# A change to a kernel

A Trainium2 kernel in raw Bass. Each change is traced through the code before it is run; then its result is given, and at the end why.

## The inputs

From the reference program:

~~~python
D_MODEL = 1024
BATCH = 1
SEQ = 512
DEPTH = 1
D_MIX = D_MODEL
ATTN_HEAD_DIM = 64
ATTN_HEADS = (D_MIX // 2) // ATTN_HEAD_DIM
ATTN_KV_HEADS = 2
ATTN_WIDTH = ATTN_HEADS * ATTN_HEAD_DIM
ATTN_KV_WIDTH = ATTN_KV_HEADS * ATTN_HEAD_DIM
WINDOW = 128
BLOCK = 128
ROPE_THETA = 10000.0
GLA_HEADS = 4
GLA_WIDTH = D_MIX - ATTN_WIDTH
GLA_DV = GLA_WIDTH // GLA_HEADS
GLA_DK = GLA_DV // 2
GLA_QK_WIDTH = GLA_HEADS * GLA_DK
GLA_GATE_RANK = 16
GLA_GATE_TAU = 16.0
GLA_CHUNK = 64
D_FF = 2816
PLE_DIM = 256
EPS = 1e-6
IN_SIZES = (ATTN_WIDTH, ATTN_KV_WIDTH, ATTN_KV_WIDTH,
            GLA_QK_WIDTH, GLA_QK_WIDTH, GLA_WIDTH, GLA_GATE_RANK, GLA_WIDTH)
D_IN = sum(IN_SIZES)
DEPTH_2 = 2
CHUNK = 64
Q_BLOCK = 128
ROPE_THETA_2 = 500000.0
ROPE_FRACTION = 4
NORM_EPS = 1e-6
N_MIXERS = 2
DIFF_HEAD_DIM = 64
DIFF_HEADS = D_MODEL // (2 * DIFF_HEAD_DIM)
DIFF_V_DIM = 2 * DIFF_HEAD_DIM
DSA_HEAD_DIM = 64
DSA_HEADS = D_MODEL // DSA_HEAD_DIM
DSA_Q_RANK = D_MODEL // 4
def setup_inputs(seed=0):
    out = dict(first_inputs(seed))
    for name, value in second_inputs(seed + 1).items():
        if name != "x":
            out[name + "_2"] = value
    return out
def setup_inputs(seed=0):
    import zlib
    import numpy as np
    out = dict(_drawn_inputs(seed))
    spreads = {}
    factors = {'q_norm': 7.131,
     'k_norm': 6.378,
     'attn_sinks': 7.237,
     'gla_b_gate': 2.745,
     'ple_gate_norm': 4.716,
     'norm_mix_2': 2.681,
     'norm_mlp_2': 2.733,
     'diff_q_norm_2': 5.074,
     'diff_k_norm_2': 5.011,
     'diff_lam_k1_2': 6.801,
     'diff_subln_2': 4.07,
     'dsa_cq_norm_2': 7.723,
     'dsa_q_norm_2': 8.0,
     'dsa_k_norm_2': 8.0}
    for name, (base, spread) in spreads.items():
        noise = np.random.default_rng([zlib.crc32(name.encode()), seed]).standard_normal(out[name].shape)
        drawn = base * np.exp(spread * noise) if base else spread * noise
        out[name] = __import__('jax').numpy.asarray(drawn.astype(out[name].dtype))
    for name, factor in factors.items():
        out[name] = (out[name] * factor).astype(out[name].dtype)
    return out
~~~

## The kernel

This version passes the check below. Parts that the changes do not touch are left out, as marked.

~~~python
from contextlib import ExitStack
import math
import numpy as np
import concourse.bass as bass
from concourse import mybir
F32 = mybir.dt.float32
F32R = mybir.dt.float32r
BF16 = mybir.dt.bfloat16
I32 = mybir.dt.int32
U8 = mybir.dt.uint8
ALU = mybir.AluOpType
ACT = mybir.ActivationFunctionType
AX = mybir.AxisListType
P = 128
# ... lines 15 to 31 left out
PAIR_UNITS = [(g, n) for g in range(KT) for n in (3, 2, 1, 0)]
# ... lines 33 to 99 left out
def plan():
    at, n = {}, 0
    for name, groups, per in (("ffn1", GROUPS1, 2), ("mix", None, 10), ("wout1", None, 4), ("ffn2", GROUPS1, 2),
                              ("gate", None, 4), ("diff", None, 12), ("wout2", None, 4),
                              ("mlp0", GROUPS2, 1), ("dsa", None, 12), ("wout3", None, 4),
                              ("mlp1", GROUPS2, 1)):
        if groups is None:
            at[name] = n
            n += per
        else:
            for g, tiles in enumerate(groups):
                at[name, g, "up"] = n
                n += per * tiles // 2
                at[name, g, "down"] = n
                n += 4
                if name == "ffn2" and g == 0:
                    at["proj"] = n
                    n += 1
    at["end"] = n
    return at
def program(nc, io, out):
    at = plan()
    NB = at["end"]
    ctx = ExitStack()
    with ctx:
        def sb(name, shape, dt=F32):
            return ctx.enter_context(nc.sbuf_tensor(name, shape, dt))
        sems = {}
        def sem(name):
            if name not in sems:
                sems[name] = ctx.enter_context(nc.semaphore(name))
            return sems[name]
        x_res = sb("x_res", [P, KT, S])
        w_raw = sb("w_raw", [P, 2, KT * BC])
        w_hi = sb("w_hi", [P, 2, KT * BC], F32R)
        w_lo = sb("w_lo", [P, 2, KT * BC], F32R)
        base = nc.sbuf_base() if callable(nc.sbuf_base) else nc.sbuf_base
        region = sb("region", [P, 4 * KT + 4, S])
        region_at = base
        KB = KT * S * 4
        def alias(name, shape, dt, offset):
            return nc.alloc_sbuf_tensor_at(name, shape, dt, offset=region_at + offset)
        xg_hi = alias("xg_hi", [P, KT, S], F32R, 0)
        xg_lo = alias("xg_lo", [P, KT, S], F32R, KB)
        h_hi = alias("h_hi", [P, KT, S], F32R, 2 * KB)
        h_lo = alias("h_lo", [P, KT, S], F32R, 3 * KB)
        free_x = alias("free_x", [P, 2 * KT, S], F32, 0)
        free_h = alias("free_h", [P, 2 * KT, S], F32, 2 * KB)
        xg2_hi, xg2_lo, h2_hi, h2_lo, free_x2, free_h2 = h_hi, h_lo, xg_hi, xg_lo, free_h, free_x
        level = alias("level", [P, 8, P], U8, 2 * KB + 14 * S * 4)
        wgu = alias("wgu", [16, 256], F32, 2 * KB + 15 * S * 4)
        rstd = alias("rstd", [P, S], F32, 4 * KB)
        rstd_tok = sb("rstd_tok", [P, NT])
        buf_a = sb("buf_a", [P, 2, S])
        buf_b = sb("buf_b", [P, 2, S])
        buf_c = sb("buf_c", [P, 2, S])
        buf_d_at = nc.sbuf_base() if callable(nc.sbuf_base) else nc.sbuf_base
        buf_d = sb("buf_d", [P, 2, S])
        ssq = alias("ssq", [P, S], F32, 4 * KB + S * 4)
        sq = alias("sq", [P, 2, S], F32, 4 * KB + 2 * S * 4)
        rs_hi = alias("rs_hi", [P, S], F32R, 4 * KB + S * 4)
        rs_part = nc.alloc_sbuf_tensor_at("rs_part", [P, 2, P], F32R, offset=buf_d_at)
        rs_sq = sb("rs_sq", [P, P])
        cos_t = sb("cos_t", [P, S])
        sin_t = sb("sin_t", [P, S])
        arena_at = nc.sbuf_base() if callable(nc.sbuf_base) else nc.sbuf_base
        arena = sb("arena", [P, 10752])
        p_hi = nc.alloc_sbuf_tensor_at("p_hi", [P, 2, S], F32R, offset=arena_at + 9728 * 4)
        p_lo = nc.alloc_sbuf_tensor_at("p_lo", [P, 2, S], F32R, offset=arena_at)
        p_raw = arena[:, 0:1024].rearrange("p (k t) -> p k t", t=S)
        kmask = nc.alloc_sbuf_tensor_at("kmask", [P, NT - 1, 2 * S], BF16, offset=arena_at + 8192 * 4)
        gains = sb("gains", [P, G_ROWS])
        gcol = sb("gcol", [P, 8])
        ident = sb("ident", [P, P])
        ident_bf = sb("ident_bf", [P, P], BF16)
        sel = sb("sel", [P, 3, 46])
        spread = sb("spread", [P, KT * P], F32R)
        rot = sb("rot", [P, P])
        inv = sb("inv", [P, 2])
        mask_bf = sb("mask_bf", [P, 5 * P], BF16)
# ... lines 180 to 185 stand in the diff
        rs_q = sb("rs_q", [P, NT, 2 * KT])
        eps_s0 = rs_q[:].rearrange("p a b -> p (a b)").rearrange("p (h j t) -> p h j t", h=2, j=NT)
        eps_rest = sm[:, 78:79]
        sm0 = sb("sm0", [P, 6, 8])
        psum = ctx.enter_context(nc.psum_tensor("psum", [P, 8, S], F32))
        bank = [psum[:, i, :] for i in range(8)]
        TILES = {"gq": 5, "gla": 4, "dq": 8, "dk": 8, "sua": 4, "sub": 4, "cq": 2, "kx": 1, "sk": 8, "sq": 8}
        def use(name, kind, v=0):
            if name in ("a2", "a3"):
                per = {"_oc": KT, "_hi": 0}.get(kind, KT * NT)
                return sem("pairs" + kind), v + (per if name == "a3" else 0)
            users = {"_hi": ("gla", "sua", "sub", "cq"), "_rot": ("gq",), "_sin": ("gq",), "_cos": ("gq",),
                     "_out": ("gq", "gla", "sua", "sub", "cq")}.get(kind, tuple(TILES))
            each = {"_rms": lambda n: 1, "_rs": lambda n: 1, "_sq": lambda n: (TILES[n] + 1) // 2,
                    "_msq": lambda n: (TILES[n] + 1) // 2}.get(kind, TILES.get)
            return sem("norm" + kind), v + sum(each(n) for n in users[:users.index(name)])
        SHARED = ("sua", "sub")
        PACK = {"dq": 0, "dk": 2, "qi": 4, "kx": 5, "sq": 6, "sk": 8}
        def packed(r):
            return sem(f"rope_in{r % 2}"), 32 * (r // 2 + 1) - (16 if r % 2 and r >= PACK["kx"] else 0)
        def turned_back(r):
            return sem(f"rope_back{r % 2}"), 32 * (r // 2 + 1)
        def rows(w, k0, nk):
            return w[P * k0:P * (k0 + nk), :].rearrange("(k p) f -> p k f", p=P)
        def wait_lo(e, c, j=0):
            e.wait_ge(sem("lo_done"), 2 * j + (c + 1))
        def load(e, c, j, src, nk=KT, cols=BC):
            if c >= 2 or not isinstance(j, int):
                e.wait_ge(sem("lo_done"), 2 * j + (c - 1))
            dst = w_raw[:, c % 2, :].rearrange("p (k f) -> p k f", f=BC)[:, 0:nk, 0:cols]
            e.dma_start(dst, src).then_inc(sem(f"landed{c % 2}"), 16)
        def used(c):
            if c == at["dsa"] + 3:
                return 2 * 2 * BC
            return KT * BC
        def hi(e, c, j=0):
            if c >= NB:
                return
            e.wait_ge(sem(f"landed{c % 2}"), 16 * j + 16 * (c // 2 + 1))
            if c >= 2:
                e.wait_ge(sem("pe_blk"), 2 * j + (c - 1))
            n = used(c)
            e.activation(w_hi[:, c % 2, 0:n], w_raw[:, c % 2, 0:n], ACT.Copy).then_inc(sem("hi_done"), 1)
        def lo(e, c, j=0):
            if c >= NB:
                return
            e.wait_ge(sem("hi_done"), 2 * j + (c + 1))
            n = used(c)
            e.tensor_tensor(w_lo[:, c % 2, 0:n], w_raw[:, c % 2, 0:n], w_hi[:, c % 2, 0:n].bitcast(F32),
                            ALU.subtract).then_inc(sem("lo_done"), 1)
        def hi_first(e, c, h):
            e.wait_ge(sem(f"landed{c}") if h else sem(f"first{c}"), 16)
            cols = slice(h * KT * BC // 2, (h + 1) * KT * BC // 2)
            ins = e.activation(w_hi[:, c, cols], w_raw[:, c, cols], ACT.Copy)
            ins.then_inc(sem("hi_done") if h else sem("hi_first"), 1)
        def lo_first(e, c, h):
            e.wait_ge(sem("hi_done") if h else sem("hi_first"), c + 1)
            cols = slice(h * KT * BC // 2, (h + 1) * KT * BC // 2)
            ins = e.tensor_tensor(w_lo[:, c, cols], w_raw[:, c, cols], w_hi[:, c, cols].bitcast(F32), ALU.subtract)
            ins.then_inc(sem("lo_done") if h else sem("lo_first"), 1)
        def hi_part(e, c, q):
            if q == 0:
                e.wait_ge(sem(f"landed{c % 2}"), 16 * (c // 2 + 1))
                e.wait_ge(sem("pe_blk"), c - 1)
            cols = slice(q * 2 * BC, (q + 1) * 2 * BC)
            ins = e.activation(w_hi[:, c % 2, cols], w_raw[:, c % 2, cols], ACT.Copy)
            ins.then_inc(sem("hi_done") if q == 3 else sem("hi_part"), 1)
        def lo_part(e, c, q):
            if q == 3:
                e.wait_ge(sem("hi_done"), c + 1)
            else:
                e.wait_ge(sem("hi_part"), q + 1)
            cols = slice(q * 2 * BC, (q + 1) * 2 * BC)
            ins = e.tensor_tensor(w_lo[:, c % 2, cols], w_raw[:, c % 2, cols], w_hi[:, c % 2, cols].bitcast(F32),
                                  ALU.subtract)
            if q == 3:
                ins.then_inc(sem("lo_done"), 1)
        def probs3(u, cc, n):
            if u == 0:
                return free_h2[:, 8 + cc, P:(n + 2) * P]
# ... lines 266 to 326 left out
        widx = sm[:, 32:64].rearrange("p (n h) -> p n h", n=NT)
        no_sinks = sm[:, 88:96]
        top8 = sm[:, 80:88]
        GN = {
            "gq": dict(tiles=[(aq[:, t, :], t, t, gcol[:, 0:1]) for t in range(4)] + [(ak, 4, 4, gains[:, G_KN:G_KN + 1])],
                       pairs=[aq[:, 0:2, :], aq[:, 2:4, :], ak.unsqueeze(1)], sel=0),
            "dq": dict(tiles=[(q2[:, t, :], q2[:, t, :], t, gcol[:, 1:2]) for t in range(KT)], sel=0,
# ... lines 334 to 343 left out
            "sua": dict(tiles=[(q2[:, t, :], t, t, gcol[:, 3:4]) for t in range(4)], sel=1,
                        pairs=[q2[:, 2 * i:2 * i + 2, :] for i in range(2)]),
            "sub": dict(tiles=[(q2[:, 4 + t, :], 4 + t, t, gcol[:, 3:4]) for t in range(4)], sel=1,
# ... lines 347 to 531 left out
        def _(pe):
# ... lines 533 to 673 left out
            def setup(g):
# ... lines 675 to 679 left out
                mm(bank[6][:, 0:1], arena[:, 2048:2176], sm[:, 64:65])
                mm(bank[6][:, 1:2], arena[:, 2176:2304], sm[:, 64:65])
                mm(bank[6][:, 8:16], mean[0:8, :], sm[0:8, 66:74]).then_inc(sem("lam_mm"), 1)
# ... lines 683 to 909 left out
            def pairs_attention(name, dsa, early=False):
                units = MASK_UNITS if dsa else PAIR_UNITS
                def score_bank(u, cc):
                    return bank[2 * ((u + 1) % 2) + cc]
                def scores(u):
                    g, n = units[u]
                    w = (n + 1) * P
                    if u >= 2:
                        pe.wait_ge(*use(name, "_exp", u - 1))
# ... lines 919 to 939 left out
                def transposes(u):
                    g, n = units[u]
                    pe.wait_ge(*use(name, "_exp" if dsa else "_prob", u + 1))
# ... lines 943 to 1009 left out
                if not dsa:
                    pe.wait_ge(*use(name, "_exp", len(units)))
# ... lines 1012 to 1015 left out
            def first_pair(t):
                if t == 2:
                    pe.wait_ge(sem("evac"), c + 11)
                    pairs_attention("a2", False, early=True)
            tok_blk(c + 11, mid=lambda t: rope_turn(3) if t == 3 else None, a=xg(4), after=first_pair,
                    two_done=sem("v_two"))
            pairs_attention("a2", False)
# ... lines 1023 to 1029 left out
            pe.wait_ge(*use("a2", "_oc", 7))
# ... lines 1031 to 1198 left out
        def _(act):
# ... lines 1200 to 1254 left out
            def sqrt_table():
                a(sm[:, 70:71], eps[:], ACT.Sqrt)
# ... lines 1257 to 1285 left out
            def setup(g):
# ... lines 1287 to 1289 left out
                a(sm[:, 74:76], bank[6][:, 0:2], ACT.Exp).then_inc(sem("lam_exp"), 1)
                tables(0)
            act.wait_ge(sem("memsets"), 1)
            a(sm[:, 70:71], eps[:], ACT.Copy)
# ... lines 1294 to 1303 left out
            def a1_exp(u):
                so = 16 * (u % 2)
# ... lines 1306 to 1308 left out
                for i in range(4):
                    a(a1_p(u)[:, i // 2, (i % 2) * 256:(i % 2 + 1) * 256],
                      bank[a1_bank(u) + i // 2][:, (i % 2) * 256:(i % 2 + 1) * 256], ACT.Exp,
                      bias=sm[:, so + 4 + i:so + 5 + i], accum_out=sm[:, so + 8 + i:so + 9 + i])
                a(sm[:, so + 12:so + 16], sm[:, so + 12:so + 16], ACT.Exp).then_inc(sem("a1_exp"), 1)
# ... lines 1314 to 1445 left out
            def pairs_attention(name, dsa):
                units = MASK_UNITS if dsa else PAIR_UNITS
                def exp(u):
                    w, so = (units[u][1] + 1) * P, 8 * (u % (4 if dsa else 8))
# ... lines 1450 to 1452 left out
                    for cc in range(2):
                        g, n = units[u]
                        row = probs3(u, cc, n) if dsa else free_h2[:, 8 + cc, 0:w] if u == 0 else free_x2[:, 2 * (u % 3) + cc, 0:w]
                        last = a(row, bank[2 * ((u + 1) % 2) + cc][:, 0:w], ACT.Exp,
                                 scale=rs_q[:, n, 2 * g + cc:2 * g + cc + 1] if dsa else 1.0,
                                 bias=sm[:, so + cc:so + cc + 1],
                                 accum_out=sums3[:, u // NT % 2, 2 * (u % NT) + cc:2 * (u % NT) + cc + 1] if dsa else
                                 sm[:, so + 2 + cc:so + 3 + cc])
                    last.then_inc(use(name, "_exp")[0], 1)
# ... lines 1462 to 1513 left out
            pairs_attention("a2", False)
# ... lines 1515 to 1566 left out
            def uq_tile(t):
# ... lines 1568 to 1574 left out
                ins = a(q2[:, t, :], pair_bank(c + 7, t), ACT.Copy, scale=gcol[:, 2:3])
# ... lines 1576 to 1621 left out
        def _(dve):
            chain = [0]
            def link(ins):
                chain[0] += 1
                ins.then_inc(sem("dve_chain"), 1)
                dve.wait_ge(sem("dve_chain"), chain[0])
            def tt(o, x, y, op):
                return dve.tensor_tensor(o, x, y, op)
            def stt(o, x, s_, y, op0, op1):
                return dve.scalar_tensor_tensor(out=o, in0=x, scalar=s_, in1=y, op0=op0, op1=op1)
# ... lines 1632 to 1635 left out
            def fin(p, t):
                dve.wait_ge(sem("xg_hi_done"), 8 * p + t + 1)
                stt(xg(p)[1][:, t, :], x_res[:, t, :], ngain(p, t), xg(p)[0][:, t, :].bitcast(F32),
                    ALU.mult, ALU.subtract).then_inc(sem("xg_done"), 1)
            def stats(p):
                dve.wait_ge(sem("rms"), p + 1)
                link(dve.reciprocal(rstd[:], rstd[:]))
                if p in (1, 4, 6):
                    link(dve.reciprocal(rstd_tok[:], rstd_tok[:]))
# ... lines 1645 to 1655 left out
            def residual(c, i, scale, p_next):
# ... lines 1657 to 1659 left out
                for m in range(2):
                    t = 2 * i + m
                    last = stt(x_res[:, t, :], two(c + i, m), scale, x_res[:, t, :], ALU.mult, ALU.add)
# ... lines 1663 to 1672 left out
            def ffn(name, groups, p, gated, scale, p_next, between=None, before_down=None, in_down=None):
                hid_hi, hid_lo = hidden(p)
                stats(p)
                for g, tiles in enumerate(groups):
# ... lines 1677 to 1689 left out
                    def square_pair(j, first=False):
                        if first:
                            lo(dve, c + 2, j)
                        for s_ in range(2):
                            evac_scaled(c + s_, buf_b, j)
                            dve.wait_ge(sem("evac"), 2 * j + (c + s_ + 1))
                            stt(buf_d[:], buf_b[:], 0.0, buf_b[:], ALU.max, ALU.mult).then_inc(sem("hmul"), 1)
# ... lines 1697 to 1718 left out
            def rs_clear():
                link(dve.memset(rs_hi[:].bitcast(F32), 0.0))
            def gn_rsqrt(name):
                dve.wait_ge(*use(name, "_rms", 1))
                if name != "sua":
                    link(dve.reciprocal(rs_sq[:], rs_sq[:]))
# ... lines 1725 to 1728 left out
                else:
                    link(ins)
                link(tt(rs_part[:, 1, :], rs_sq[:], rs_part[:, 0, :].bitcast(F32), ALU.subtract))
# ... lines 1732 to 1736 left out
            def sua_seed():
                dve.wait_ge(*use("a2", "_ptc", 22))
                ts(sua_stat, sua_stat, eps_rest, None, ALU.add).then_inc(use("sua", "_rms")[0], 1)
                dve.wait_ge(*use("sua", "_rms", 1))
                link(ts(rs_sq[:].bitcast(I32), sua_stat.bitcast(I32), -0.5, 1597463007.0, ALU.mult, ALU.add))
            def sua_newton():
                t = buf_d[:, 1, 0:P]
                link(tt(t, rs_sq[:], rs_sq[:], ALU.mult))
                link(stt(t, t, -0.5, sua_stat, ALU.mult, ALU.mult))
                link(stt(rs_sq[:], t, 1.5, rs_sq[:], ALU.add, ALU.mult))
            def gn_scale(name, i):
# ... lines 1748 to 1752 left out
                else:
                    ins = stt(o, spread_bank(name, i), g, z, ALU.mult, ALU.mult)
# ... lines 1755 to 1797 left out
            def angles(k):
                dve.wait_ge(sem("pos_mm"), k + 1)
                ang, turns, r = buf_a[:, 0, :], buf_a[:, 1, :], buf_b[:, 0, :]
                link(ts(ang, bank[7], 1024.0, inv[:, k:k + 1], ALU.mult, ALU.mult))
                link(ts(turns, ang, 1 / TWO_PI, ROUND, ALU.mult, ALU.add))
                link(ts(turns, turns, -ROUND, None, ALU.add))
                left, src = TWO_PI, ang
                for _ in range(3):
                    part = few_bits(left)
                    link(stt(r, turns, -part, src, ALU.mult, ALU.add))
                    left, src = left - part, r
                link(stt(r, turns, -left, r, ALU.mult, ALU.add))
                link(ts(sin_t[:], r, 3.1415925, -3.1415925, ALU.min, ALU.max))
                link(stt(cos_t[:], sin_t[:], -1.0, sin_t[:], ALU.mult, ALU.max))
                ts(cos_t[:], cos_t[:], -1.0, math.pi / 2, ALU.mult, ALU.add).then_inc(sem("angles"), 1)
            def setup(g):
                if g == 1:
                    dve.wait_ge(sem("lam_exp"), 1)
                    link(ts(no_sinks, bank[6][:, 8:16], -1024.0, None, ALU.mult))
                    link(tt(gcol[:, 4:5], sm[:, 75:76], sm[:, 74:75], ALU.subtract))
                    link(ts(gcol[:, 4:5], gcol[:, 4:5], -LAM_INIT, None, ALU.add))
# ... lines 1819 to 1825 left out
                link(dve.tensor_copy(mask_bf[:], arena[:, 0:5 * P]))
                tt(sm[:, 64:65], gains[:, G_LQ:G_LQ + 1], gains[:, G_LK:G_LK + 1], ALU.mult)
                ts(sm[0:8, 66:74], ident[0:8, 0:8], gains[0:8, G_SINK:G_SINK + 1], None, ALU.mult).then_inc(sem("lam_prod"), 1)
# ... lines 1829 to 1840 left out
            def all_gains():
                for i, g in enumerate((G_QN, G_DQ, G_SQ)):
                    ts(gcol[:, i:i + 1], gains[:, g:g + 1], HD ** -0.5, None, ALU.mult)
                link(ts(gcol[:, 3:4], gains[:, G_SUB:G_SUB + 1], 1.0 - LAM_INIT, None, ALU.mult))
# ... lines 1845 to 1869 left out
            stt(buf_c[:], buf_a[:], -1.0, buf_a[:], ALU.mult, ALU.max).then_inc(sem("gate_abs"), 1)
# ... lines 1871 to 1873 left out
            link(tt(buf_b[:], buf_b[:], buf_c[:], ALU.subtract))
# ... lines 1875 to 1917 left out
            link(last)
# ... lines 1919 to 1926 left out
            def a1_max(h):
                so = 16 * (h % 2)
                dve.wait_ge(sem("a1_s"), h + 1)
                link(dve.tensor_reduce(sm[:, so:so + 4],
# ... lines 1931 to 1933 left out
                low = sm[:, so + 4:so + 8].rearrange("p (a b) -> p a b", b=2)
                link(stt(low, sm[:, so:so + 4].rearrange("p (a b) -> p a b", b=2), -1.0, sink, ALU.mult, ALU.min))
                tt(sm[:, so + 12:so + 16].rearrange("p (a b) -> p a b", b=2), low, sink, ALU.subtract).then_inc(sem("a1_m"), 1)
            def a1_norm(h):
                so = 16 * (h % 2)
                dve.wait_ge(sem("a1_exp"), h + 1)
                link(tt(sm[:, so + 8:so + 12], sm[:, so + 8:so + 12], sm[:, so + 12:so + 16], ALU.add))
                link(dve.reciprocal(sm[:, so + 8:so + 12], sm[:, so + 8:so + 12]))
                pv = a1_p(h).rearrange("p a (b k) -> p (a b) k", k=2 * P)
                tt(pv, pv, sm[:, so + 8:so + 12].unsqueeze(2).to_broadcast([P, 4, 2 * P]), ALU.mult).then_inc(sem("a1_prob"), 1)
# ... lines 1944 to 2000 left out
            for h in range(4):
# ... lines 2002 to 2004 left out
                stt(gla_o[:, h, :], bank[4 + h], gains[:, G_GLA:G_GLA + 1], gog[:, h, :], ALU.mult, ALU.mult).then_inc(sem("gla_oc"), 1)
            gn_split("gla", h_hi, h_lo)
            for i in range(4):
                residual(at["wout1"], i, 1.0, 2)
            def p_split():
                dve.wait_ge(sem("p_hi"), 1)
                dve.tensor_tensor(p_lo[:], p_raw, p_hi[:].bitcast(F32), ALU.subtract).then_inc(sem("p_lo"), 1)
            def embed(g):
                if g == 0:
                    lo(dve, at["proj"] + 2)
                    dve.wait_ge(sem("p_in"), 32)
                    dve.tensor_copy(pos_row, arena[0:1, 1024:1536].bitcast(I32)).then_inc(sem("pos_f32"), 1)
            def embed_down(g, i):
                if g != 1:
                    return
                if i == 0:
                    dve.wait_ge(sem("emb_rms"), 1)
                    link(dve.reciprocal(emb_rms, emb_rms))
                if i < 2:
                    for t in range(4 * i, 4 * i + 4):
                        last = stt(emb[:, t, :], emb[:, t, :], gains[:, G_PLE + t:G_PLE + t + 1], emb_rms, ALU.mult, ALU.mult)
                    link(last)
                if i == 2:
                    angles(1)
            ffn("ffn2", GROUPS1, 2, True, 0.5, 3, between=embed, before_down=p_split, in_down=embed_down)
            stats(3)
            c = at["gate"]
            for i in range(4):
                evac_scaled(c + i, buf_a)
                dve.wait_ge(sem("sig"), i + 1)
                ei, si = emb[:, 2 * i:2 * i + 2, :], sig[:, 2 * i:2 * i + 2, :]
                link(tt(ei, ei, si, ALU.mult))
                for t in (2 * i, 2 * i + 1):
                    tt(x_res[:, t, :], x_res[:, t, :], emb[:, t, :], ALU.add).then_inc(sem("ple_x"), 1)
                if i < 3:
                    lo(dve, c + 2 + i)
                for t in (2 * i, 2 * i + 1):
                    fin(4, t)
                if i == 3:
                    lo(dve, c + 2 + i)
            c = at["diff"]
            stats(4)
            rs_clear()
            for i in range(4):
                evac_scaled(c + i, q2[:, 2 * i:2 * i + 2, :])
                lo(dve, c + 2 + i)
            gn_rsqrt("dq")
            dve.wait_ge(sem("tables"), 2)
            for i in range(4):
                evac_scaled(c + 4 + i, k2[:, 2 * i:2 * i + 2, :])
                lo(dve, c + 6 + i)
                for t in (range(4), range(4, 8), (), ())[i]:
                    gn_scale("dq", t)
                if i in (1, 2):
                    rope(i - 1)
            gn_rsqrt("dk")
            link(dve.tensor_copy(eps_rest, eps[:]))
            for n in range(NT):
                dve.memset(sm[32 * n:32 * n + 8, 78:79], 0.0)
            for i in range(3):
                evac_tok(c + 8 + i, v2, i * BC)
                lo(dve, c + 10 + i)
                for t in (range(4), range(4, 8), ())[i]:
                    gn_scale("dk", t)
                if i == 1:
                    rope(2)
            def v_first(turn):
                dve.wait_ge(sem("v_two"), turn)
                for t in (0, 1):
                    last = ts(v2[:, t, 3 * BC:4 * BC], two(c + 11, 0)[:, t * BC:(t + 1) * BC], rstd_tok[:, t:t + 1], None, ALU.mult)
                last.then_inc(sem("v_rows"), 1)
            def pairs_attention(name, dsa, between=None, early=False):
                units = MASK_UNITS if dsa else PAIR_UNITS
                def smax(u):
                    g, n = units[u]
                    w, so, b = (n + 1) * P, 8 * (u % (4 if dsa else 8)), 2 * ((u + 1) % 2)
                    dve.wait_ge(*use(name, "_s", u + 1))
                    ins = dve.tensor_reduce(sm[:, so:so + 2], psum[:, b:b + 2, 0:w], AX.X, ALU.max, negate=True)
                    if dsa:
                        link(ins)
                        ins = tt(sm[:, so:so + 2], sm[:, so:so + 2], rs_q[:, n, 2 * g:2 * g + 2], ALU.mult)
# ... lines 2086 to 2094 stand in the diff
                        dve.wait_ge(*use(name, "_t", u - 1))
                    stt(d, p1, sm[:, so + 4:so + 5], p0, ALU.mult, ALU.add).then_inc(use(name, "_prob")[0], 1)
                    if u % NT == NT - 1:
                        g = u // NT
                        s0 = sm[:, 32 * (g % 2):32 * (g % 2) + 32].rearrange("p (j e) -> p j e", e=8)[:, :, 2:3].to_broadcast([P, NT, 2])
                        stt(eps_s0[:, g // 4, :, 2 * (g % 4):2 * (g % 4) + 2], s0, eps[:], s0, ALU.mult, ALU.mult).then_inc(sem("eps_s0"), 1)
                def recips(q):
                    dve.wait_ge(*use(name, "_exp", NT * q + 4))
                    dve.reciprocal(recip3[:, q % 2, :], sums3[:, q % 2, :]).then_inc(sem("a3_recip"), 1)
                def divide(q):
                    dve.wait_ge(*use(name, "_pv", NT * q + 4))
                    dve.wait_ge(sem("a3_rows"), q + 1)
                    if q >= 2:
                        dve.wait_ge(*use(name, "_oc", q - 1))
                    tt(buf_c[:, q % 2, :], bank[6], buf_d[:, q % 2, :], ALU.mult).then_inc(sem("a3_raw"), 1)
                def out_tile(g):
                    dve.wait_ge(*use(name, "_hi", g + 1))
                    n, g0 = 1 + g // 2, 4 * (g % 2)
                    part = slice(n * P, (n + 1) * P)
                    tt(h2_lo[:, g0:g0 + 4, part], buf_c[:, g % 2, :].rearrange("p (a q) -> p a q", q=P),
                       h2_hi[:, g0:g0 + 4, part].bitcast(F32), ALU.subtract).then_inc(use(name, "_oc")[0], 1)
                if early:
                    smax(0)
                    return
                if not dsa:
                    norm(0)
                    rope_add(3)
                smax(1)
                for u, (g, n) in enumerate(units):
                    if not dsa and u:
                        norm(u)
                    if dsa and u % NT == 2:
                        recips(u // NT)
                    if u + 2 < len(units):
                        smax(u + 2)
                    if dsa and u % NT == 0 and u:
                        divide(u // NT - 1)
                    if between:
                        between(u)
                    if dsa and u % NT == 1 and u > NT:
                        out_tile(u // NT - 1)
                if dsa:
                    divide(len(units) // NT - 1)
                    out_tile(len(units) // NT - 1)
            v_first(1)
            pairs_attention("a2", False, early=True)
            rope_sin(3)
            dve.wait_ge(sem("pe_blk"), c + 12)
            def in_a2(u):
                if u in (3, 5, 7, 9):
                    lo_part(dve, c + 13, u // 2 - 1)
                if u == 23:
                    sua_seed()
                if u in (24, 25, 26):
                    sua_newton()
                if u == 27:
                    gn_rsqrt("sua")
            pairs_attention("a2", False, between=in_a2)
            gn_split("sua", h2_hi, h2_lo, rsqrt=False)
            gn_split("sub", h2_hi, h2_lo)
            for i in range(4):
                residual(at["wout2"], i, 1.0, 5)
            ffn("mlp0", GROUPS2, 5, False, 1.0, 6)
            c = at["dsa"]
            stats(6)
            rs_clear()
            def halves(n, v):
                return v.rearrange("p (a k) -> p a k", a=2) if n == 3 else v
            def score_row(n):
                row = index_score[n]
                return (row, row[:, 1, P:2 * P]) if n == 3 else (row[:, 0:(n + 1) * P], row[:, n * P:(n + 1) * P])
            def index_sum(n, between=None):
                w = (n + 1) * P
                sc, last = score_row(n)
                for hh in range(8):
                    u = 8 * (n - 1) + hh
                    dve.wait_ge(sem("dot_relu"), u + 1)
                    if hh == 0:
                        ts(sc, halves(n, buf_c[:, u % 2, 0:w]), widx[:, n, 0:1], None, ALU.mult).then_inc(sem("dot_acc"), 1)
                    else:
                        dve.wait_ge(sem("dot_acc"), u)
                        stt(sc, halves(n, buf_c[:, u % 2, 0:w]), widx[:, n, hh:hh + 1], sc, ALU.mult, ALU.add).then_inc(sem("dot_acc"), 1)
# ... lines 2177 to 2179 left out
                link(tt(last, last, chunk_mask, ALU.add))
# ... lines 2181 to 2228 left out
            link(dve.tensor_copy(w_hi[:, (c + 8) % 2, KT * BC // 2:KT * BC], w_raw[:, (c + 8) % 2, KT * BC // 2:KT * BC]))
# ... lines 2230 to 2252 left out
            dve.reciprocal(rs_q[:], bank[4][:, P:2 * P].rearrange("p (n r) -> p n r", r=32)[:, :, 0:16]).then_inc(sem("rs_q"), 1)
            take(2, 2)
            def first_max(h):
# ... lines 2256 to 2259 left out
                link(dve.tensor_reduce(m, heads8(bank0(h)), AX.X, ALU.max, negate=True))
# ... lines 2261 to 2263 left out
            def first_norm(h):
                dve.wait_ge(sem("n0_exp"), h + 1)
                r = sm0[:, 3 * h + 2, :]
                link(dve.reciprocal(r, sm0[:, 3 * h + 1, :]))
                tt(heads8(p0[h]), heads8(p0[h]), r.unsqueeze(2).to_broadcast([P, 8, P]), ALU.mult).then_inc(sem("n0_prob"), 1)
            def first_lo(h):
                dve.wait_ge(sem("n0_hi"), h + 1)
                tt(h2_lo[:, 4 * h:4 * h + 4, 0:P], bank[6 + h].rearrange("p (a q) -> p a q", q=P),
                   h2_hi[:, 4 * h:4 * h + 4, 0:P].bitcast(F32), ALU.subtract).then_inc(sem("n0_oc"), 1)
            first_max(0)
            take(2, 2)
            first_norm(0)
            first_max(1)
            take(2, 4)
            first_norm(1)
            first_lo(0)
            take(2, 16)
            mask(2)
            take(3, 1)
            v_first(2)
            take(3, 1)
            pairs_attention("a3", True, early=True)
            take(3, 1)
            def top(u):
                if u == 1:
                    dve.wait_ge(sem("kmask_done"), 2)
                    first_lo(1)
                if u < 12:
                    take(3, 1)
                if u == 12:
                    take(3, 16)
                    mask(3)
            pairs_attention("a3", True, between=top)
            dve.wait_ge(sem(f"landed{(c + 15) % 2}"), 16 * ((c + 15) // 2 + 1))
            for i in range(4):
                residual(at["wout3"], i, 1.0, 7)
            ffn("mlp1", GROUPS2, 7, False, 1.0, None)
            for i, (src, m, cols) in enumerate(last_outs):
                dve.wait_ge(sem("out_mm"), i + 1)
                tt(x_res[:, KT - 2 + m, cols], src, x_res[:, KT - 2 + m, cols], ALU.add).then_inc(sem("out_sum"), 1)
        @block.gpsimd
        def _(pool):
            def add_squares(ready, done, r0, d0, dst):
                for t in range(1, KT):
                    pool.wait_ge(sem(ready), r0 + t + 1)
                    if t == 1:
                        ins = pool.tensor_tensor(dst, sq[:, 0, :], sq[:, 1, :], ALU.add)
                    else:
                        pool.wait_ge(sem(done), d0 + t - 1)
                        ins = pool.tensor_tensor(dst, dst, sq[:, t % 2, :], ALU.add)
                    ins.then_inc(sem(done), 1)
            def fin(p):
                add_squares("sq_done", "ssq_done", 8 * p, 7 * p, ssq[:])
            def gq_cos():
                for i in range(5):
                    pool.wait_ge(*use("gq", "_nrm", i + 1))
                    if i >= 2:
                        pool.wait_ge(*use("gq", "_out", i - 1))
                    pool.tensor_tensor(buf_c[:, i % 2, :], buf_a[:, i % 2, :], cos_t[:], ALU.mult).then_inc(use("gq", "_cos")[0], 1)
            def pack_cos(r):
                pool.wait_ge(sem("rope_rot"), r + 1)
                pool.tensor_tensor(buf_a[:, r % 2, :], buf_a[:, r % 2, :], cos_t[:], ALU.mult).then_inc(sem("rope_cos"), 1)
            def gla_q(q, q_raw, e):
                pool.wait_ge(sem("gla_e"), e)
                pool.tensor_tensor(q, q, q_raw, ALU.mult).then_inc(sem("gla_q"), 1)
            def level_q(l, e):
                gla_q(odd(ql[l], l), blocks(flat(gq), l)[:, :, 1, :], e)
            fin(0)
            fin(1)
            pool.wait_ge(sem("tables"), 1)
            gq_cos()
            gla_q(qx1, gq, 1)
            level_q(0, 2)
            gla_q(qx2, gq[:, :, 256:512], 3)
            level_q(1, 4)
            level_q(2, 5)
            gla_q(qx3, gq[:, :, 384:512], 7)
            level_q(5, 8)
            pool.wait_ge(sem("pe_blk"), at["mix"] + 10)
            pool.memset(free_x[:, 10:15, :], 0.0).then_inc(sem("gla_clear"), 1)
            for l, e in ((3, 9), (4, 10), (6, 11)):
                level_q(l, e)
            fin(2)
            add_squares("emb_sq", "emb_ssq", 0, 0, emb_sum)
            fin(3)
            fin(4)
# ... lines 2350 to 2355 stand in the diff
                pack_cos(r)
            def lo_parts(c):
                pool.wait_ge(sem("hi_done"), c + 1)
                pool.wait_ge(sem("lo_done"), c)
                pool.wait_ge(sem(f"landed{(c + 1) % 2}"), 16 * ((c + 1) // 2 + 1))
                for q in range(4):
                    part = slice(q * S, (q + 1) * S)
                    last = pool.tensor_tensor(w_lo[:, c % 2, part], w_raw[:, c % 2, part], w_hi[:, c % 2, part].bitcast(F32),
                                              ALU.subtract)
                last.then_inc(sem("lo_done"), 1)
            for b in range(10, 14):
                lo_parts(at["dsa"] + b)
            fin(7)
INPUTS = ["x", "p", "ffn1_norm", "ffn1_w_gate", "ffn1_w_up", "ffn1_w_down", "mix_norm", "w_in", "q_norm", "k_norm",
          "attn_sinks", "gla_w_gate_up", "gla_b_gate", "gla_out_norm", "w_out", "ffn2_norm", "ffn2_w_gate", "ffn2_w_up",
          "ffn2_w_down", "ple_gate_norm", "ple_w_gate", "ple_w_proj", "ple_norm", "positions_2", "norm_mix_2",
          "norm_mlp_2", "mlp_w1_2", "mlp_w2_2", "diff_w_in_2", "diff_q_norm_2", "diff_k_norm_2", "diff_lam_q1_2",
          "diff_lam_k1_2", "diff_lam_q2_2", "diff_lam_k2_2", "diff_subln_2", "diff_w_out_2", "dsa_w_in_2",
          "dsa_cq_norm_2", "dsa_w_uq_2", "dsa_w_uq_idx_2", "dsa_q_norm_2", "dsa_k_norm_2", "dsa_w_out_2"]
def kernel(**inputs):
    import concourse.bacc as bacc
    from concourse.bass_utils import run_bass_kernel_spmd
    nc = bacc.Bacc("TRN2", target_bir_lowering=False, num_devices=1)
    arrays, io = {}, {}
    given = {name: np.ascontiguousarray(inputs[name]) for name in INPUTS if name not in GAIN_ROWS}
    given["x"] = np.ascontiguousarray(inputs["x"].reshape(S, D).T)
    given["p"] = np.ascontiguousarray(inputs["p"].reshape(S, 2 * P).T)
    given["gains"] = gain_columns(inputs)
    for name, a in {**given, **constants()}.items():
        arrays["in_" + name] = a
        io[name] = nc.dram_tensor("in_" + name, a.shape, mybir.dt.from_np(a.dtype), kind="ExternalInput").ap()
    out = nc.dram_tensor("out_0", (D, S), F32, kind="ExternalOutput").ap()
    program(nc, io, out)
    r = run_bass_kernel_spmd(nc, [arrays], core_ids=[0])
    return np.ascontiguousarray(r.results[0]["out_0"].T).reshape(1, S, D)
~~~

## The check

Each version is built for the chip and then run in the instruction-level simulator with its race detector on. The run must end, and the outputs must be finite and agree with the reference within bounds. A version can fail by a data race, a semaphore race, a deadlock, NaN or inf, wrong values, a read of memory that it has not written, or a refusal by the build. The simulator fills memory that was never written with NaN and refuses most reads of bytes that still belong to an earlier tile.

## Change 1, to the kernel above

~~~diff
--- before.py
+++ after.py
@@ -180,6 +180,7 @@
         mean = sb("mean", [P, P])
         eps = sb("eps", [P, 1])
         one = sb("one", [P, 1])
+        minus_one = sb("minus_one", [P, 1])
         sm = sb("sm", [P, 96])
         sums3 = sb("sums3", [P, 2, 8])
         recip3 = sb("recip3", [P, 2, 8])
@@ -2086,9 +2087,7 @@
                     ins.then_inc(use(name, "_m")[0], 1)
                 def norm(u):
                     w, so = (units[u][1] + 1) * P, 8 * (u % 8)
-                    dve.wait_ge(*use(name, "_exp", u + 1))
-                    link(dve.reciprocal(sm[:, so + 5:so + 6], sm[:, so + 3:so + 4]))
-                    link(stt(sm[:, so + 4:so + 5], sm[:, so + 2:so + 3], gcol[:, 4:5], sm[:, so + 5:so + 6], ALU.mult, ALU.mult))
+                    dve.wait_ge(sem("a2_factor"), u + 1)
                     p0, p1 = (free_x2[:, 2 * (u % 3) + cc, 0:w] if u else free_h2[:, 8 + cc, 0:w] for cc in range(2))
                     d = free_x2[:, 6 + u % 2, 0:w]
                     if u >= 2:
@@ -2350,6 +2349,16 @@
             pool.wait_ge(sem("tables"), 2)
             for r in range(4):
                 pack_cos(r)
+            pool.memset(minus_one[:], -1.0).then_inc(sem("minus_one"), 1)
+            pool.wait_ge(sem("minus_one"), 1)
+            def factor(u):
+                so = 8 * (u % 8)
+                pool.wait_ge(sem("a2_exp"), u + 1)
+                pool.tensor_tensor(sm[:, so + 5:so + 6], sm[:, so + 3:so + 4], minus_one[:], ALU.pow).then_inc(sem("a2_recip"), 1)
+                pool.wait_ge(sem("a2_recip"), u + 1)
+                pool.tensor_scalar(sm[:, so + 4:so + 5], sm[:, so + 5:so + 6], sm[:, so + 2:so + 3], gcol[:, 4:5], ALU.mult, ALU.mult).then_inc(sem("a2_factor"), 1)
+            for u in range(len(PAIR_UNITS)):
+                factor(u)
             fin(5)
             fin(6)
             for r in range(4, 10):
~~~

### Trace

1. The diff, hunk by hunk.
- Hunk 1 adds the SBUF tensor `minus_one`, [P, 1] F32, between `one` and `sm`.
- Hunk 2 removes three lines from the Vector `norm(u)`: the wait `use(name, "_exp", u + 1)`, the linked reciprocal into `sm[:, so+5]`, and the linked `stt` into `sm[:, so+4]`. One wait on `sem("a2_factor")` at `u + 1` replaces them.
- Hunk 3 adds to the Pool stream, after the `pack_cos(r)` loop for r = 0..3 and before `fin(5)`: a memset of `minus_one` with its wait, then `factor(u)` for all of `PAIR_UNITS`. The semaphores are `minus_one`, `a2_exp`, `a2_recip` and `a2_factor`; the columns are `so+2` to `so+5` of `sm`.

2. Hunk 1, space and name. The tensor needs 4 bytes per partition, before any padding. The growth is small and the whole total cannot be formed from the printed lines, so no sum is made. A tensor and a semaphore now share the name `minus_one`. The same pairing exists for `rs_q`: `rs_q = sb("rs_q", ...)` beside `.then_inc(sem("rs_q"), 1)`. The two names come from separate calls, and that pair builds.

3. Initialising `minus_one`. `pool.memset(minus_one[:], -1.0).then_inc(sem("minus_one"), 1)` is followed by `pool.wait_ge(sem("minus_one"), 1)`. The only reader is the `pow` instruction, on the same queue after that wait. The increment is on the memset itself, so the bytes have landed when 1 is seen.

4. Operands on Pool. All of `sm`, `minus_one` and `gcol` are SBUF, so the ban on PSUM for this engine is not touched. Shapes are [P, 1] throughout. `tensor_scalar` takes two pointer scalars, `sm[:, so+2]` and `gcol[:, 4:5]`, both F32. Whether `ALU.pow` as a `tensor_tensor` operation is accepted on Pool is not something the Trainium skill says. This leaves a small build risk open.

5. Arithmetic, had it run. The old form was reciprocal(sum1) in `so+5`, then `so+4` = `so+2` * gcol4 * `so+5`. The new form is pow(sum1, -1), then `so+5` * `so+2` * gcol4. The products are equal up to rounding. `gcol[:, 4:5]` is written in the Vector `setup(1)`, long before the diff blocks.

6. Who meets the first Pool wait of `factor`? For u = 0, so = 0, and the line is `pool.wait_ge(sem("a2_exp"), u + 1)`, that is, `a2_exp` >= 1. The producer of `so+2` and `so+3` is the Scalar `exp(u)`, whose second activation ends in `last.then_inc(use(name, "_exp")[0], 1)` with name "a2".
- In `use`, the first branch reads `if name in ("a2", "a3"):` and returns `sem("pairs" + kind), v + ...`. With kind "_exp" that is `sem("pairs_exp")`.
- `sem(name)` looks up `sems` by the string itself and creates a new semaphore if the string is absent. `"a2_exp"` and `"pairs_exp"` are thus two different hardware semaphores.
- After unit 0, `pairs_exp` holds 1 and `a2_exp` holds 0.

7. Could another line increment `a2_exp`? The printed streams are checked for it. The first-layer exponentials increment `sem("a1_exp")`, the zero-block ones are awaited as `n0_exp`, and the layers a2 and a3 go through `use`. The removed Vector wait also went through `use(name, "_exp", u + 1)`, so it waited on `pairs_exp`. The PE waits `use(name, "_exp", u - 1)` and `use(name, "_exp", len(units))` go the same way. No printed line increments a semaphore spelled `a2_exp`; the diff itself only waits on it. Parts of the Scalar stream are left out, but the increment after the activation that makes these sums is printed, and it names `pairs_exp`.

8. The Pool stream in order. Before `factor(0)`, the four `pack_cos` trips wait on `rope_rot` 1 to 4. Does that itself form a circle? `rope_turn(3)` is issued from `tok_blk(c + 11, mid=...)` at t == 3, before the PE's main `pairs_attention("a2", False)`, and the Vector's `rope_sin(3)` comes before its main pass, so nothing printed ties `pack_cos(3)` to a norm. Some of those lines are hidden, but the placement adds no dependence of its own. Pool then reaches `factor(0)` and stops at `a2_exp` >= 1 with value 0.

9. Vector. The early call does `smax(0)` and returns. The main call starts with `norm(0)`, whose first wait is `a2_factor` >= 1. The only increment is on the `tensor_scalar` in `factor(0)`, behind Pool's stuck wait. Vector therefore stops before `rope_add(3)` and `smax(1)`. A middle trip such as u = 16 (so = 0 again, waits at 17) and the last, u = 31 (so = 56, waits at 32), are never reached on either queue.

10. The other engines. PE `transposes(0)` waits on `use("a2", "_prob", 1)`, that is `pairs_prob` >= 1. It is incremented only by the `stt` in `norm(0)` behind the Vector wait. Scalar can finish exp(0), but unit 1 needs `smax(1)`, which sits behind `norm(0)`. With `pairs_prob` at 0 all four streams end up blocked, and no DMA completion increments either missing semaphore.

11. Does anything fail earlier on the way? The dropped `link` calls carry their own waits: `chain[0]` is counted as the program is built, so later `dve_chain` targets shift consistently. The removed `pairs_exp` wait in `norm` also guarded the reading of the probability rows; its replacement would be reached through Pool, but no read occurs after a stuck wait. The `sm` slots that Pool would reuse, `so+4` (against Vector's read eight units before) and `so+5`, are likewise never touched. The only new memory accesses executed are the memset and nothing else, so no race or NaN arises from the change before the stall.

12. Weighing. The mismatch of `sem("a2_exp")` with `sem("pairs_exp")` stops the run on every schedule. Refusal of `pow` on Pool by the build would be met before it, but no printed rule supports that refusal. The forecast is a deadlock: Pool waits for ever in `factor(0)`, and Vector behind it in `norm(0)`.

Verdict before the run: it deadlocks (chance of passing: 3 in 100).

### Result

The version deadlocked.

~~~text
DeadlockException: Deadlock detected!
simulate(): machine quiescent with 47 timeline(s) still parked — deadlock:
  core 0 I-10665: parked on SemWait { wait: SyncWait { sync_type: semaphore, id: 231, ant_name: Some("pairs_m"), wait_mode: sem_ge_imm, wait_value: Some(2), wait_reg: None }, receive_overhead_ns: 8 }
  core 0 I-13046: parked on SemWait { wait: SyncWait { sync_type: semaphore, id: 243, ant_name: Some("a2_factor"), wait_mode: sem_ge_imm, wait_value: Some(1), wait_reg: None }, receive_overhead_ns: 7 }
  core 0 I-14754: parked on SemWait { wait: SyncWait { sync_type: semaphore, id: 247, ant_name: Some("a2_exp"), wait_mode: sem_ge_imm, wait_value: Some(1), wait_reg: None }, receive_overhead_ns: 35 }
[cut]
~~~

## Trying a fix

Step 6 found it: the third printed line, a2_exp at 1, is Pool in `factor(0)`. Step 9 explains the second, a2_factor at 1, Vector in `norm(0)`; step 10 the first, pairs_m at 2, Scalar before unit 1. Pool must wait through `use`.

~~~diff
--- before.py
+++ after.py
@@ -2354,5 +2354,5 @@
             def factor(u):
                 so = 8 * (u % 8)
-                pool.wait_ge(sem("a2_exp"), u + 1)
+                pool.wait_ge(*use("a2", "_exp", u + 1))
                 pool.tensor_tensor(sm[:, so + 5:so + 6], sm[:, so + 3:so + 4], minus_one[:], ALU.pow).then_inc(sem("a2_recip"), 1)
                 pool.wait_ge(sem("a2_recip"), u + 1)
~~~

Pool now waits on pairs_exp, which Scalar raises once per unit, so a2_factor rises 1 to 32 and Vector goes on. Vector gets the exponential rows in order through Pool. Slots of `sm` return after 8 units, while `smax(u + 8)` follows `norm(u + 6)`, so reuse is ordered. The build evidently took `pow`; its execution on Pool, hidden until now, is the main risk, with left-out uses of `sm` a smaller one. Chance of passing: 85 in 100.

The patched version passed the check.

The run confirms that the wait and the increment now name one semaphore, and that `ALU.pow` on Pool builds and gives values within bounds; the patched version was not run on a chip. The patch cures the fault and gives up no part of the change. That the `pairs_m` line is Scalar's rests on a left-out wait, so the try's reading of it is only likely.

## Why change 1 failed

The rule comes from the code: `sem` identifies a semaphore by its literal string and creates one for a string not seen before, so a misspelt wait builds without complaint. Before the change, the Vector `norm(u)` asked `use` for the name and got the one that Scalar increments. A chip would hang too (not run): the Trainium skill's page "Debugging Trainium Hangs" names unsatisfiable semaphore waits as a cause.

The trace in hindsight. The forecast was right. Step 6 decided it, by expanding the helper and comparing the result with the literal name; steps 9 and 10 then followed the stall to the other parked waits, and they hold. The open doubt in steps 4 and 12, whether `ALU.pow` is accepted on Pool, is settled for this check: the failing version reached the simulator, and the patched version passed with the same instruction. The shared name `minus_one` in step 2 is settled likewise. Step 7 rested partly on left-out Scalar lines and step 8 on hidden rope lines; the runs agree with both.

To carry over. When a wait is moved to another engine in code that names semaphores through a helper such as `use`, expand the helper and check that the new wait names the semaphore that the producer increments, above all where the lookup silently creates unknown names.
